# Extra idle TensorE matmuls in the SWA transpose phase, the gMLP turn loop and the second-half Y turns

A Trainium2 kernel in raw Bass, reviewed for correctness before it was run.

## The reference

~~~python
import math
import jax, jax.numpy as jnp
from jax import lax
import numpy as np
D_MODEL = 1024
BATCH = 1
SEQ = 1024
DEPTH = 1
CHUNK = 64
D_MIX = D_MODEL
W_GROUP = D_MIX // 4
GMLP_GROUPS = 4
GMLP_DG = W_GROUP // GMLP_GROUPS
GMLP_CHUNK = 128
DSA_HEADS = 4
DSA_HEAD_DIM = W_GROUP // DSA_HEADS
IDX_HEADS = 8
IDX_DIM = 32
DSA_TOPK = 256
DSA_QBLK = 128
POOL_GROUPS = 4
POOL_DG = W_GROUP // POOL_GROUPS
POOL_WINDOWS = (2, 4, 8, 16)
SWA_HEADS = 4
SWA_KV_HEADS = 2
SWA_HEAD_DIM = W_GROUP // SWA_HEADS
SWA_WINDOW = 128
REL_BUCKETS = 32
REL_MAX_DIST = 1024
D_FF = 2816
CONV_WIDTH = 3
EPS = 1e-6
NEG_INF = -1e30
IN_WIDTHS = (2 * W_GROUP,
             W_GROUP, W_GROUP, W_GROUP,
             IDX_HEADS * IDX_DIM, IDX_DIM, IDX_HEADS,
             W_GROUP,
             W_GROUP,
             SWA_KV_HEADS * SWA_HEAD_DIM,
             SWA_KV_HEADS * SWA_HEAD_DIM)
N_IN = (2 * W_GROUP + 3 * W_GROUP + IDX_HEADS * IDX_DIM + IDX_DIM + IDX_HEADS
        + W_GROUP + W_GROUP + 2 * SWA_KV_HEADS * SWA_HEAD_DIM)
kernel_name = "hybrid_parallel_mixer_streaming_encoder"
def _rms(x):
    xf = x.astype(jnp.float32)
    return (xf * lax.rsqrt(jnp.mean(xf * xf, axis=-1, keepdims=True) + EPS)).astype(x.dtype)
def rms_norm(x, g):
    return _rms(x) * g
def rel_bucket(rel):
    nb = REL_BUCKETS // 2
    max_exact = nb // 2
    ret = jnp.where(rel > 0, nb, 0)
    n = jnp.abs(rel)
    nf = jnp.maximum(n, 1).astype(jnp.float32)
    large = max_exact + (jnp.log(nf / max_exact) / math.log(REL_MAX_DIST / max_exact)
                         * (nb - max_exact)).astype(jnp.int32)
    large = jnp.minimum(large, nb - 1)
    return ret + jnp.where(n < max_exact, n, large)
def gmlp_mixer(z, ws, bs):
    bsz, seq = z.shape[:2]
    z = jax.nn.gelu(z)
    u, vv = z[..., :W_GROUP], z[..., W_GROUP:]
    vf = vv.reshape(bsz, seq, GMLP_GROUPS, GMLP_DG).astype(jnp.float32)
    mu = vf.mean(-1, keepdims=True)
    var = jnp.mean((vf - mu) ** 2, axis=-1, keepdims=True)
    vn = ((vf - mu) * lax.rsqrt(var + EPS)).astype(z.dtype)
    vn = vn.reshape(bsz, seq // GMLP_CHUNK, GMLP_CHUNK, GMLP_GROUPS, GMLP_DG)
    pos_chunk = jnp.arange(GMLP_CHUNK) // CHUNK
    mask = pos_chunk[:, None] >= pos_chunk[None, :]
    s = jnp.einsum('gij,bnjgd->bnigd', jnp.where(mask, ws, 0), vn) + bs.T[:, :, None]
    return u * s.reshape(bsz, seq, W_GROUP)
def dsa_mixer(q, k, v, qi, ki, wi, rel_tab):
    bsz, seq = q.shape[:2]
    topk = min(DSA_TOPK, seq // 4)
    nblk = seq // DSA_QBLK
    key_chunk = jnp.arange(seq) // CHUNK
    def to_blocks(a):
        return jnp.moveaxis(a.reshape(bsz, nblk, DSA_QBLK, *a.shape[2:]), 1, 0)
    def one_block(args):
        qi_b, wi_b, q_b, blk = args
        qpos = blk * DSA_QBLK + jnp.arange(DSA_QBLK)
        qchunk = qpos // CHUNK
        admissible = key_chunk[None, :] <= qchunk[:, None]
        dots = jnp.einsum('bqhd,bsd->bqhs', qi_b, ki).astype(jnp.float32) * (IDX_DIM ** -0.5)
        score = jnp.einsum('bqh,bqhs->bqs', wi_b.astype(jnp.float32) * (IDX_HEADS ** -0.5),
                           jax.nn.relu(dots))
        score = jnp.where(admissible[None], score, -jnp.inf)
        _, idx = lax.top_k(score, topk)
        valid = (idx // CHUNK) <= qchunk[None, :, None]
        k_sel = jax.vmap(lambda a, i: a[i])(k, idx)
        v_sel = jax.vmap(lambda a, i: a[i])(v, idx)
        bias = rel_tab[rel_bucket(idx - qpos[None, :, None])]
        logits = (jnp.einsum('bqhd,bqkhd->bqhk', q_b, k_sel).astype(jnp.float32)
                  * (DSA_HEAD_DIM ** -0.5) + jnp.moveaxis(bias, -1, 2).astype(jnp.float32))
        logits = jnp.where(valid[:, :, None, :], logits, NEG_INF)
        p = jax.nn.softmax(logits, axis=-1)
        return jnp.einsum('bqhk,bqkhd->bqhd', p.astype(v.dtype), v_sel)
    outs = lax.map(one_block, (to_blocks(qi), to_blocks(wi), to_blocks(q), jnp.arange(nblk)))
    return jnp.moveaxis(outs, 0, 1).reshape(bsz, seq, DSA_HEADS * DSA_HEAD_DIM)
def pool_mixer(z, w, scale):
    bsz, seq = z.shape[:2]
    zf = z.astype(jnp.float32)
    cs = jnp.cumsum(zf, axis=1)
    count = jnp.arange(1, seq + 1, dtype=jnp.float32)[:, None]
    outs = []
    for g, win in enumerate(POOL_WINDOWS):
        sl = slice(g * POOL_DG, (g + 1) * POOL_DG)
        c_g = cs[..., sl]
        lower = jnp.pad(c_g, ((0, 0), (win, 0), (0, 0)))[:, :seq]
        outs.append((c_g - lower) / jnp.minimum(count, win) - zf[..., sl])
    pooled = jnp.concatenate(outs, axis=-1).astype(z.dtype).reshape(bsz, seq, POOL_GROUPS, POOL_DG)
    y = jnp.einsum('bsgc,gcd->bsgd', pooled, w).reshape(bsz, seq, W_GROUP)
    return y * scale
def _shift_chunks(a, s):
    if s == 0:
        return a
    pad = [(0, 0)] * a.ndim
    pad[1] = (s, 0)
    return jnp.pad(a, pad)[:, :a.shape[1]]
def swa_mixer(q, k, v, sinks, rel_tab):
    bsz, seq = q.shape[:2]
    nc = seq // CHUNK
    nband = SWA_WINDOW // CHUNK
    gq = SWA_HEADS // SWA_KV_HEADS
    qc = q.reshape(bsz, nc, CHUNK, SWA_KV_HEADS, gq, SWA_HEAD_DIM)
    kc = k.reshape(bsz, nc, CHUNK, SWA_KV_HEADS, SWA_HEAD_DIM)
    vc = v.reshape(bsz, nc, CHUNK, SWA_KV_HEADS, SWA_HEAD_DIM)
    kb = jnp.concatenate([_shift_chunks(kc, s) for s in range(nband - 1, -1, -1)], axis=2)
    vb = jnp.concatenate([_shift_chunks(vc, s) for s in range(nband - 1, -1, -1)], axis=2)
    i = jnp.arange(CHUNK)[:, None]
    j = jnp.arange(nband * CHUNK)[None, :]
    rel = j - (nband - 1) * CHUNK - i
    bias = jnp.moveaxis(rel_tab[rel_bucket(rel)], -1, 0).reshape(
        SWA_KV_HEADS, gq, CHUNK, nband * CHUNK).astype(jnp.float32)
    logits = (jnp.einsum('bnqkgd,bnjkd->bnkgqj', qc, kb).astype(jnp.float32)
              * (SWA_HEAD_DIM ** -0.5) + bias)
    key_chunk = jnp.arange(nc)[:, None] - (nband - 1) + (jnp.arange(nband * CHUNK) // CHUNK)[None, :]
    logits = jnp.where((key_chunk >= 0)[None, :, None, None, None, :], logits, NEG_INF)
    sink = sinks.astype(jnp.float32).reshape(SWA_KV_HEADS, gq)[:, :, None, None]
    m = jnp.maximum(logits.max(-1, keepdims=True), sink)
    e = jnp.exp(logits - m)
    p = e / (e.sum(-1, keepdims=True) + jnp.exp(sink - m))
    out = jnp.einsum('bnkgqj,bnjkd->bnqkgd', p.astype(v.dtype), vb)
    return out.reshape(bsz, seq, SWA_HEADS * SWA_HEAD_DIM)
def conv_glu(h, w_up, conv_w, conv_b, w_down):
    a, gate = jnp.split(h @ w_up, 2, axis=-1)
    a = lax.conv_general_dilated(a, conv_w[:, None, :], window_strides=(1,),
                                 padding=((CONV_WIDTH - 1, 0),),
                                 dimension_numbers=('NWC', 'WIO', 'NWC'),
                                 feature_group_count=D_FF) + conv_b
    return (jax.nn.gelu(a) * gate) @ w_down
def setup_inputs(seed: int = 0) -> dict:
    key = jax.random.key(seed)
    ks = jax.random.split(key, 20)
    def nrm(k, shape, s):
        return jax.random.normal(k, shape, jnp.float32) * s
    return {
        "x": nrm(ks[0], (BATCH, SEQ, D_MODEL), 1.0),
        "c": nrm(ks[1], (BATCH, D_MODEL), 1.0),
        "w_ada": nrm(ks[2], (DEPTH, D_MODEL, 6 * D_MODEL), 0.5 * D_MODEL ** -0.5),
        "b_ada": nrm(ks[3], (DEPTH, 6 * D_MODEL), 0.01),
        "norm1_g": 1.0 + nrm(ks[4], (DEPTH, D_MODEL), 0.02),
        "norm2_g": 1.0 + nrm(ks[5], (DEPTH, D_MODEL), 0.02),
        "w_in": nrm(ks[6], (DEPTH, D_MODEL, N_IN), D_MODEL ** -0.5),
        "gmlp_ws": nrm(ks[7], (DEPTH, GMLP_GROUPS, GMLP_CHUNK, GMLP_CHUNK), GMLP_CHUNK ** -0.5),
        "gmlp_bs": 1.0 + nrm(ks[8], (DEPTH, GMLP_GROUPS, GMLP_CHUNK), 0.02),
        "pool_w": nrm(ks[9], (DEPTH, POOL_GROUPS, POOL_DG, POOL_DG), POOL_DG ** -0.5),
        "pool_scale": 0.5 + nrm(ks[10], (DEPTH, W_GROUP), 0.1),
        "swa_sinks": nrm(ks[11], (DEPTH, SWA_HEADS), 0.5),
        "rel_bias": nrm(ks[12], (REL_BUCKETS, DSA_HEADS + SWA_HEADS), 0.5),
        "mix_out_g": 1.0 + nrm(ks[13], (DEPTH, D_MIX), 0.02),
        "w_out": nrm(ks[14], (DEPTH, D_MIX, D_MODEL), D_MIX ** -0.5),
        "ffn_w_up": nrm(ks[15], (DEPTH, D_MODEL, 2 * D_FF), D_MODEL ** -0.5),
        "ffn_conv_w": nrm(ks[16], (DEPTH, CONV_WIDTH, D_FF), CONV_WIDTH ** -0.5),
        "ffn_conv_b": nrm(ks[17], (DEPTH, D_FF), 0.01),
        "ffn_w_down": nrm(ks[18], (DEPTH, D_FF, D_MODEL), D_FF ** -0.5),
        "final_g": 1.0 + nrm(ks[19], (D_MODEL,), 0.02),
    }
def reference(x, c, w_ada, b_ada, norm1_g, norm2_g, w_in, gmlp_ws, gmlp_bs, pool_w, pool_scale,
              swa_sinks, rel_bias, mix_out_g, w_out, ffn_w_up, ffn_conv_w, ffn_conv_b, ffn_w_down,
              final_g):
    bsz, seq, _ = x.shape
    offs = np.cumsum(IN_WIDTHS)[:-1].tolist()
    cond = jax.nn.silu(c)
    for l in range(DEPTH):
        mod = cond @ w_ada[l] + b_ada[l]
        sh1, sc1, g1, sh2, sc2, g2 = [m[:, None, :] for m in jnp.split(mod, 6, axis=-1)]
        h = rms_norm(x, norm1_g[l]) * (1.0 + sc1) + sh1
        z = h @ w_in[l]
        za, zq, zk, zv, zqi, zki, zwi, zc, zdq, zdk, zdv = jnp.split(z, offs, axis=-1)
        ya = gmlp_mixer(za, gmlp_ws[l], gmlp_bs[l])
        yb = dsa_mixer(zq.reshape(bsz, seq, DSA_HEADS, DSA_HEAD_DIM),
                       zk.reshape(bsz, seq, DSA_HEADS, DSA_HEAD_DIM),
                       zv.reshape(bsz, seq, DSA_HEADS, DSA_HEAD_DIM),
                       zqi.reshape(bsz, seq, IDX_HEADS, IDX_DIM), zki, zwi,
                       rel_bias[:, :DSA_HEADS])
        yc = pool_mixer(zc, pool_w[l], pool_scale[l])
        yd = swa_mixer(zdq.reshape(bsz, seq, SWA_HEADS, SWA_HEAD_DIM),
                       zdk.reshape(bsz, seq, SWA_KV_HEADS, SWA_HEAD_DIM),
                       zdv.reshape(bsz, seq, SWA_KV_HEADS, SWA_HEAD_DIM),
                       swa_sinks[l], rel_bias[:, DSA_HEADS:])
        y = _rms(jnp.stack([ya, yb, yc, yd], axis=2)).reshape(bsz, seq, D_MIX) * mix_out_g[l]
        x = x + g1 * (y @ w_out[l])
        h = rms_norm(x, norm2_g[l]) * (1.0 + sc2) + sh2
        x = x + g2 * conv_glu(h, ffn_w_up[l], ffn_conv_w[l], ffn_conv_b[l], ffn_w_down[l])
    return rms_norm(x, final_g)
_drawn_inputs = setup_inputs
def setup_inputs(seed=0):
    import zlib
    import numpy as np
    out = dict(_drawn_inputs(seed))
    spreads = {}
    factors = {'b_ada': 3.544,
     'norm1_g': 5.956,
     'norm2_g': 8.0,
     'gmlp_bs': 8.0,
     'swa_sinks': 8.0,
     'mix_out_g': 8.0,
     'ffn_conv_b': 8.0,
     'final_g': 2.83}
    for name, (base, spread) in spreads.items():
        noise = np.random.default_rng([zlib.crc32(name.encode()), seed]).standard_normal(out[name].shape)
        drawn = base * np.exp(spread * noise) if base else spread * noise
        out[name] = __import__('jax').numpy.asarray(drawn.astype(out[name].dtype))
    for name, factor in factors.items():
        out[name] = (out[name] * factor).astype(out[name].dtype)
    return out
~~~

## The kernel before

This version passed the check below.

Parts that the change does not touch are left out, as marked.

~~~python
from contextlib import ExitStack
import numpy as np
import concourse.bass as bass
from concourse import mybir
F32 = mybir.dt.float32
F32R = mybir.dt.float32r
F16 = mybir.dt.float16
I32 = mybir.dt.int32
U8 = mybir.dt.uint8
ALU = mybir.AluOpType
ACT = mybir.ActivationFunctionType
AX = mybir.AxisListType.X
P = 128
D = 1024
S = 1024
KD = D // P
NBLK = S // P
HALF = 512
HB = HALF // P
W = 256
DFF = 2816
NF = DFF // P
GROUPS = (8, 8, 6)
EPS = 1e-6
NEG = -1e30
IDX_HEADS, IDX_DIM = 8, 32
HEADS, HD = 4, 64
TOPK = 256
ROUNDS = TOPK // 8
DROP_BLOCK = 2
DROP_ROUNDS = (3 * P - TOPK) // 8
NO_KEY = -3.0e38
TAKEN = -3.4e38
TAKEN_BELOW = -3.2e38
U_QI, U_KIWI, U_Q, U_K, U_V, U_C, U_DQ, U_DK, U_DV, U_A = 0, 2, 3, 5, 7, 9, 11, 13, 14, 15
N_IN = 19
N_OUT = KD
N_FFN = 2 * NF + len(GROUPS) * KD
N_HALF = N_OUT + N_FFN
N_UNITS = N_IN + N_HALF
WI_COL = 32
TOP_BLOCKS = range(2, NBLK)
LATE_BLOCKS = range(HB, NBLK)
SEARCHES = (range(4, 6), range(6, 8))
SEARCH_STEPS = 35
BASE = 16512
# ... lines 47 to 55 left out
def build(nc, a, out):
    with ExitStack() as ctx:
        def at(name, shape, offset):
            return nc.alloc_sbuf_tensor_at(name, shape, F32, offset=BASE + offset)
        def sem(name):
            return ctx.enter_context(nc.semaphore(name))
        RA, RB, RC, RD, RE, RG, RH = 0, 65536, 98304, 131072, 155648, 163840, 180736
        RM = RH + 24576
# ... lines 64 to 139 left out
        def small(name, shape):
# ... lines 141 to 143 left out
            return t
        ident = small("ident", [P, P])
        ws_t = small("ws_t", [P, 4, P])
        pool_s = small("pool_s", [P, W])
# ... lines 148 to 186 left out
        ps = ctx.enter_context(nc.psum_tensor("ps", [P, 8, 512], F32))
# ... lines 188 to 191 left out
        f_dram = nc.dram_tensor("f_dram", (8, S + P), F32, kind="Internal")
        bias_rows = bass.AP(tensor=f_dram, offset=0, ap=[[1, P], [S + P, HEADS], [1, HALF]])
        qi_dram = nc.dram_tensor("qi_dram", (2, IDX_HEADS, IDX_DIM, S), F32, kind="Internal")
        qk_dram = nc.dram_tensor("qk_dram", (2, 2 * HEADS, HD, S), F32, kind="Internal")
# ... lines 196 to 274 left out
        swa_turned = sem("swa_turned")
        swa_probs = sem("swa_probs")
        swa_product = sem("swa_product")
        swa_out_ready = sem("swa_out_ready")
# ... lines 279 to 314 left out
        DOTS = dot_chunks()
# ... lines 316 to 329 left out
        N_SEQ = N_IN + 2 * N_HALF
        N_FIRST = 4
        DOT_UNIT = 5
        DOT_STEPS = len(DOTS) // IDX_HEADS
        FIN_BANKS = (4, 0)
        IDLE_BANK = 5
        FIRST_LATE = HEADS * HB
        U_POOL = 14
        GATE_BANKS = (2, 3, 6, 7)
        Y_BANKS = ((6, 7, 2, 3, 4, 5, 0, 1), (6, 7, 0, 1, 6, 7, 0, 1))
        Y_GROUPS = (0, 2, 3, 1)
        Y_ORDER = tuple(2 * m + i for m in Y_GROUPS for i in range(2))
        PAIRS = 2 * HB
        BEHIND = 2
        ADA_UNIT = 3
        EARLY = [b for b in TOP_BLOCKS if b not in LATE_BLOCKS]
        TOP_STEPS = N_IN - DOT_UNIT
# ... lines 347 to 372 left out
        def _(sp):
            sp.dma_start(cond[:], a["c"].partition_broadcast(P)).then_inc(c_loaded, 16)
            xs = a["x"].rearrange("(k p) s -> p k s", p=P)
            for i in range(4):
                sp.dma_start(x_sb[:, 2 * i:2 * i + 2], xs[:, 2 * i:2 * i + 2]).then_inc(x_loaded[i], 16)
                if i == 0:
                    sp.dma_start(rel[:], a["rel_bias"]).then_inc(rel_loaded, 16)
                    sp.dma_start(onehot[:], a["onehot"]).then_inc(rel_loaded, 16)
            for name, dst in (("b_ada", b_ada), ("norm_g", norm_g), ("ident", ident)):
                sp.dma_start(dst[:], a[name]).then_inc(first_params_loaded, 16)
            w = a["w"].rearrange("u p k c -> u p (k c)")
# ... lines 384 to 427 left out
            for b in range(2):
                sp.wait_ge(dsa_logits_ready, HEADS * (b + 1))
                load_queries(sp, b + 2)
            def loads(first, count, h):
                with sp.Fori(0, count // 2, 1) as i:
                    for j in range(2):
                        sp.wait_ge(w_lo_ready, first + j - 1 + 2 * i)
# ... lines 435 to 471 left out
        def _(pool):
# ... lines 473 to 569 left out
            for h in range(2):
                nb = half_base(h)
                def pairs(base, count):
                    with pool.Fori(0, count, 1) as i:
                        for j in (2, 3):
                            w_lo_unit((base + j) % 2, base + j + 1 + 2 * i)
# ... lines 576 to 586 left out
                for g, nf, nu, nd, f0 in group_bases(h):
                    F = 2 + NF * h + f0
# ... lines 589 to 611 left out
        def _(act):
# ... lines 613 to 640 left out
            act.activation(rms_x[:], ps[:, 4:6].rearrange("p b c -> p (b c)"), ACT.Copy).then_inc(rms_kept, 1)
            def split_tiles(t0, n0, count, tmp, hi_t, bias, after):
                for g in range(count):
                    act.wait_ge(norm_scaled, t0 + g + 1)
                    act.activation(r(hi_t(g)), tmp[:, g % 2], ACT.Identity, bias=bias(g)).then_inc(norm_hi, 1)
# ... lines 646 to 656 left out
            def relus(quad):
# ... lines 658 to 662 left out
                b = DOTS[i][0]
                if b + 2 < NBLK and DOTS[i + 1][0] != b:
                    stack_queries(b + 2)
            def pool_scale(row, sums, win):
# ... lines 667 to 772 left out
            def swa_probs_back(b, j):
# ... lines 774 to 777 left out
                if b == 0:
                    act.activation(swa_pt[:, j, 1::2], src[:, 1::2], ACT.Copy).then_inc(swa_probs, 1)
                else:
                    act.activation(swa_pt[:, j], src, ACT.Copy).then_inc(swa_probs, 1)
            gate_inputs(0)
            gate_inputs(1)
# ... lines 784 to 796 left out
            for h in range(2):
                nb = half_base(h)
                def exps(i):
                    b = i // 2
                    for e in range(2):
                        hd = 2 * (i % 2) + e
                        I = HEADS * b + hd
# ... lines 804 to 921 left out
                J = 4 * KD * h
# ... lines 923 to 964 left out
                for g, nf, nu, nd, f0 in group_bases(h):
                    F = 2 + NF * h + f0
                    if (h, g) == (0, 2):
                        for f in range(nf):
                            I = FIRST_LATE + 2 * f
# ... lines 970 to 981 left out
                        for k in range(KD):
                            I = FIRST_LATE + 2 * nf + k
# ... lines 984 to 1020 left out
        def _(dve):
            def vlink(ins):
                link(dve, dve_chain, ins)
            def add_squares(n0, count, ring, acc):
                for n in range(n0, n0 + count):
                    dve.wait_ge(squares_ready, n + 1)
                    dve.tensor_tensor(acc, acc, ring[:, n % 2], ALU.add).then_inc(squares_added, 1)
# ... lines 1028 to 1078 left out
            dve.wait_ge(params_loaded, 16 * 8)
            def split_tiles(t0, n0, count, make, tmp, lo_t, shift):
                if n0:
                    dve.wait_ge(norm_lo, n0)
                make(0).then_inc(norm_scaled, 1)
                for g in range(count):
                    if g + 1 < count:
                        if g >= 1:
                            dve.wait_ge(norm_lo, n0 + g)
# ... lines 1088 to 1104 left out
            def accumulate(quad):
                for i in range(4 * quad, 4 * quad + 4):
# ... lines 1107 to 1112 left out
                    else:
                        dve.wait_ge(scores_added, i)
                        dve.scalar_tensor_tensor(out=dst, in0=ps[:, 4 + i % 4, 0:n], scalar=wgt, in1=dst,
                                                 op0=ALU.mult, op1=ALU.add).then_inc(scores_added, 1)
                if h == IDX_HEADS - 1 and k0 + n == P * (b + 1):
                    dve.wait_ge(scores_added, 4 * quad + 4)
                    vlink(dve.memset(score[0:64, SC[b] + P * (b + 1) - 64:SC[b] + P * (b + 1)], -NO_KEY if b == DROP_BLOCK else NO_KEY))
# ... lines 1120 to 1220 left out
            for step in range(TOP_STEPS):
                if step < DOT_STEPS:
# ... lines 1223 to 1225 left out
                    accumulate(2 * step + 1)
                while step and taken < early_done[step]:
                    early_round()
                if taken == ROUNDS and step + 1 < TOP_STEPS:
                    search_for(9.0)
            dve.wait_ge(keys_counted, counted)
# ... lines 1232 to 1295 left out
            for h in range(2):
                nb = half_base(h)
                x2 = x2_of[h]
                def soft(i):
# ... lines 1300 to 1305 left out
                    for e in range(2):
                        hd = 2 * (i % 2) + e
                        I = HEADS * b + hd
# ... lines 1309 to 1320 left out
                    for e in range(2):
                        hd = 2 * (i % 2) + e
                        I = HEADS * b + hd
# ... lines 1324 to 1361 left out
                def y_scales(groups, roots):
# ... lines 1363 to 1365 left out
                    for m_ in groups:
                        dve.tensor_tensor(diag_y[:, m_], ident[:].unsqueeze(1).to_broadcast([P, HB, P]),
                                          y_scale[:, 4 * m_:4 * m_ + 4].unsqueeze(2).to_broadcast([P, HB, P]),
                                          ALU.mult).then_inc(y_diag_ready, 1)
# ... lines 1370 to 1383 left out
                if h == 0:
                    for k in range(NBLK + BEHIND + 1):
# ... lines 1386 to 1396 left out
                        if k == 1:
                            pool_outputs(1)
                        if k >= BEHIND + 2 and k % 2 == 0:
                            early_out((k - BEHIND - 2) // 2)
                        if k < 2:
# ... lines 1402 to 1453 left out
                    columns_beside_search(nb, 2 * KD, s0 - KD, 2.0)
                else:
                    root(2)
                    vlink(dve.memset(sum2[:], 0.0))
                    for g in range(KD):
                        column(nb + g, x2[:, g], 2 + g % 2, mod[:, 2 * KD + g:2 * KD + g + 1], (s0 - KD + g, g % 2))
                        if g == 0:
                            dve.wait_ge(rms_spread, 3)
                        final_norm(0, g)
                root(1 + 2 * h)
                dve.wait_ge(rms_spread, 2 + 2 * h)
                split_tiles(N1 + KD * h, n0 + KD, KD,
                            lambda g: dve.scalar_tensor_tensor(out=h2_t_of[h][:, g % 2], in0=x2[:, g],
                                                               scalar=scale_g[:, 1, g:g + 1], in1=ps[:, 6],
                                                               op0=ALU.mult, op1=ALU.mult),
                            h2_t_of[h], lambda g: (h2_lo[:, g], h2_hi[:, g]),
                            lambda g: mod[:, 3 * KD + g:3 * KD + g + 1])
                def up(f, w_row, u, done, between=None):
                    dve.wait_ge(conv_in_ready, f + 1)
                    dve.scalar_tensor_tensor(out=ps[:, u], in0=conv_in[:, u, 1:HALF + 1],
                                             scalar=conv_w[:, w_row, 1:2], in1=ps[:, u],
                                             op0=ALU.mult, op1=ALU.add).then_inc(conv_tap_added, 1)
                    dve.wait_ge(conv_tap_added, f + 1)
                    dve.scalar_tensor_tensor(out=ps[:, u], in0=conv_in[:, u, 0:HALF],
                                             scalar=conv_w[:, w_row, 0:1], in1=ps[:, u],
                                             op0=ALU.mult, op1=ALU.add).then_inc(conv_done, 1)
                    if between:
                        between()
                    dve.wait_ge(gelu_ready, f + 1)
                    dve.wait_ge(unit_done, done)
                    dve.wait_ge(act_lo_ready, f - 1)
                    dve.tensor_tensor(act_f[:, u], conv_t[:, u], ps[:, 4 + u], ALU.mult).then_inc(act_ready, 1)
                for g, nf, nu, nd, f0 in group_bases(h):
                    F = 2 + NF * h + f0
                    if h == 1:
                        with dve.Fori(0, nf // 2, 1) as i:
                            for u in range(2):
                                up(F + u + 2 * i, f0 + u + 2 * i, u, nu + 2 + 2 * u + 4 * i)
                        column_loop(nd, 5 * KD, s0 if g == 2 else 0)
                        continue
                    if g < 2:
                        for f in range(nf):
                            up(F + f, f0 + f, f % 2, nu + 2 + 2 * f, lambda: search_for(2.2))
                            search_for(4.6)
                        columns_beside_search(nd, 5 * KD, 0, 3.6)
                        continue
                    for f in range(nf):
                        I = FIRST_LATE + 2 * f
                        late_soft(I)
                        if f in (3, 5):
                            late_out(HB + (f - 3) // 2)
                        up(F + f, f0 + f, f % 2, nu + 2 + 2 * f, lambda: late_soft(I + 1))
                    assert next(pieces, None) is None
                    vlink(dve.memset(sum2[:], 0.0))
                    for k in range(KD):
                        if k < 4:
                            late_soft(FIRST_LATE + 2 * nf + k)
                        if k in (2, 6):
                            late_out(NBLK - 2 + (k - 2) // 4)
                        column(nd + k, x2[:, k], k % 2, mod[:, 5 * KD + k:5 * KD + k + 1], (s0 + k, k % 2), sq_bank(0, 2))
                        if k == 6:
                            scale_late_rows((0, 1))
            root(4)
            dve.wait_ge(rms_spread, 5)
            for g in range(KD):
                final_norm(1, g)
        @block.tensor
        def _(pe):
            for signal in (halo_in, halo_out, conv_in_ready, conv_done, gelu_ready, act_ready, act_hi_ready, act_lo_ready, conv_tap_added):
                pe.sem_inc(signal, 2)
            pe.sem_inc(residual_added, 2)
            def turn_over(count):
                for _ in range(count):
                    pe.matmul(ps[:, IDLE_BANK, 0:P], ident[:], ident[:], start=True, stop=True)
            def over_features(m, count, bank, sums, blocks=HB):
                if m:
                    turn_over(8)
                row_sums(count, bank, sums, blocks)
                if m:
                    turn_over(3)
                spread(m, bank, blocks)
                if m in (1, 3):
                    turn_over(11)
            def row_sums(count, bank, sums, blocks=HB):
                pe.wait_ge(squares_added, count)
                for t in range(blocks):
                    mm = pe.matmul(ps[:, bank, t:t + 1], sums[:, P * t:P * t + P], ones[:, 0:1], start=True, stop=True)
                mm.then_inc(mean_square, 1)
            def spread(m, bank, blocks=HB):
                pe.wait_ge(root_inverted, m + 1)
                for t in range(blocks):
                    tr = pe.transpose(ps[:, bank + t // HB, P * (t % HB):P * (t % HB) + P],
                                      root_r[:, t:t + 1].to_broadcast([P, P]), ident[:])
                tr.then_inc(rms_spread, 1)
            pe.wait_ge(consts_set, 3)
            pe.wait_ge(rel_loaded, 32)
            for i in range(3):
                last = pe.matmul(ps[0:8, i, 0:384], rel[:], onehot[:, 384 * i:384 * i + 384], start=True, stop=True)
            last.then_inc(bias_row_made, 1)
            over_features(0, KD, 4, sum_x, NBLK)
            pe.wait_ge(bias_row_out, 1)
            def first_units():
                for kk in range(KD):
                    pe.wait_ge(norm_lo, kk + 1)
                    for n in range(N_FIRST):
                        if kk == 0:
                            pe.wait_ge(w_lo_ready, n + 1)
                        hi_t, lo_t = w_of(n)
                        for bank, xh, xl in in_parts(n):
                            pe.matmul(ps[:, bank], r(hi_t[:, kk]), r(xh(kk)), start=(kk == 0), stop=False)
                            pe.matmul(ps[:, bank], r(hi_t[:, kk]), r(xl(kk)), start=False, stop=False)
                        for bank, xh, xl in in_parts(n):
                            mm = pe.matmul(ps[:, bank], r(lo_t[:, kk]), r(xh(kk)), start=False, stop=(kk == KD - 1))
                        if kk == KD - 1:
                            mm.then_inc(unit_done, 1)
            def gemm(slot, nk, parts, ready, *waits, tiles=None, beside=None, first=None, order=None):
                hi_t, lo_t = first or (w_hi[:, slot], w_lo[:, slot])
                pe.wait_ge(w_lo_ready, ready)
                for signal, val in waits:
                    pe.wait_ge(signal, val)
                for i, kk in enumerate(order or range(nk)):
                    last_k = i == nk - 1
                    if tiles:
                        pe.wait_ge(*tiles(i))
                    for bank, xh, xl in parts:
                        pe.matmul(ps[:, bank], r(hi_t[:, kk]), r(xh(kk)), start=(i == 0), stop=False)
                        pe.matmul(ps[:, bank], r(hi_t[:, kk]), r(xl(kk)), start=False, stop=False)
                    for bank, xh, xl in parts:
                        mm = pe.matmul(ps[:, bank], r(lo_t[:, kk]), r(xh(kk)), start=False, stop=last_k)
                    if beside and not last_k:
                        beside(kk)
                mm.then_inc(unit_done, 1)
            def in_parts(n):
                return [(bank_of(n) + i,
                         lambda kk, i=i: h_hi[:, kk, HALF * i:HALF * i + HALF],
                         lambda kk, i=i: h_lo[:, kk, HALF * i:HALF * i + HALF]) for i in range(2)]
            def dot(i):
                if i == 0:
                    pe.wait_ge(wi_scaled, 2)
                    pe.wait_ge(ki_lo_ready, 1)
                b, k0, n, h = DOTS[i]
                if h == 0:
                    pe.wait_ge(qi_loaded[b % 2], 48 * (b // 2))
                if i >= 4:
                    pe.wait_ge(scores_added, i - 3)
                pe.matmul(ps[:, 4 + i % 4, 0:n], r(qi_st[:, b % 2, h]), r(ki_st[:, k0:k0 + n]),
                          start=True, stop=True).then_inc(dots_done, 1)
            def v_turn(g, src):
                if g >= 3:
                    pe.wait_ge(v_out, g - 2)
                for t in range(HB):
                    blk = HB * (g % 2) + t
                    tr = pe.transpose(ps[:, 4 + g % 3, P * t:P * t + P], src[:, P * blk:P * blk + P], ident[:])
                tr.then_inc(v_turned, 1)
            first_units()
            for n in range(N_FIRST, N_IN):
                if n == DOT_UNIT:
                    pe.wait_ge(unit_out, N_FIRST)
                    for b in TOP_BLOCKS:
                        mm = pe.matmul(ps[:, 6, 8 * (b - 2):8 * (b - 2) + 8], kiwi[:, P * b:P * b + P],
                                       ident[:, WI_COL:WI_COL + IDX_HEADS], start=True, stop=True)
                    mm.then_inc(wi_turned, 1)
                step = n - DOT_UNIT
                gemm(n % 2, KD, in_parts(n), n + 1, (unit_out, n - 3 if n < N_FIRST + 2 else n - 1),
                     *([(qi_lo_ready, n - 3)] if n < N_FIRST + 2 else []),
                     beside=(lambda kk: dot(IDX_HEADS * step + kk)) if 0 <= step < DOT_STEPS else None, first=w_of(n))
                if 0 <= step < DOT_STEPS:
                    dot(IDX_HEADS * step + KD - 1)
                if n == U_A:
                    pe.wait_ge(scores_added, len(DOTS))
                    pe.wait_ge(unit_out, U_V + 2)
                    for g in range(4):
                        v_turn(g, stage[g // 2])
                if n == U_A + 1:
                    pe.wait_ge(unit_out, U_DV + 1)
                    for g in range(4, 6):
                        v_turn(g, stage[2])
            def gate_turn(b):
                if b >= 2:
                    pe.wait_ge(gm_out, b - 1)
                for t in range(4):
                    tr = pe.transpose(ps[:, 4 + b % 2, P * t:P * t + P], za_t[:, t, P * b:P * b + P], ident[:])
                tr.then_inc(gm_turned, 1)
            def swa_logits(b):
                c0 = P if b == 0 else 0
                if b >= 1:
                    pe.wait_ge(swa_biased, b)
                for h in (0, 2, 1, 3):
                    rows = slice(64 * (h // 2), 64 * (h // 2) + 64)
                    mm = pe.matmul(ps[:, 2 + h // 2, 2 * P * (h % 2) + c0:2 * P * (h % 2) + 2 * P],
                                   dq[rows, h % 2, P * b:P * b + P], dk[rows, P * (b - 1) + c0:P * (b + 1)],
                                   start=True, stop=True)
                mm.then_inc(swa_logits_ready, 1)
            def swa_turn(b, j):
                pe.wait_ge(swa_exp, HEADS * b + 2 * j + 2)
                pe.wait_ge(swa_probs, 2 * b + j)
                for hh in range(2):
                    for c in ([1] if b == 0 else [0, 1]):
                        at_ = P * (2 * hh + c)
                        tr = pe.transpose(ps[:, 6, at_:at_ + P], logit[:, b % 2, 2 * j + hh, P * c:P * c + P], ident[:])
                tr.then_inc(swa_turned, 1)
            def swa_values(b):
                cs = [1] if b == 0 else [0, 1]
                pe.wait_ge(swa_probs, 2 * b + 2)
                if b >= 1:
                    pe.wait_ge(swa_out_ready, b)
                for h in range(HEADS):
                    for c in cs:
                        mm = pe.matmul(ps[:, 7, HD * h:HD * h + HD],
                                       swa_pt[:, h // 2, 2 * (h % 2) + c], dv[:, b - 1 + c, HD * (h // 2):HD * (h // 2) + HD],
                                       start=(c == cs[0]), stop=(c == 1))
                mm.then_inc(swa_product, 1)
            def pooled(half):
                if half == 0:
                    pe.wait_ge(pool_ready, 1)
                    pe.wait_ge(pool_w_loaded, 16)
                else:
                    pe.wait_ge(pool_out_ready, half)
                for b in range(4 * half, 4 * half + 4):
                    for t in range(2):
                        at_ = W * (b % 2) + P * t
                        mm = pe.matmul(ps[:, (b // 2) % 2, at_:at_ + P], zc[t][:, 16 + P * b:16 + P * b + P],
                                       pool_w[:, t], start=True, stop=True)
                mm.then_inc(pool_done, 1)
            pe.wait_ge(unit_out, N_IN - 1)
            swa_logits(0)
            pe.wait_ge(unit_out, N_IN)
            for b in range(NBLK):
                gate_turn(b)
                if b == 3:
                    swa_logits(1)
            pe.wait_ge(v_out, 6)
            pe.wait_ge(gm_out, NBLK)
            def gating(g):
                if g == 0:
                    pe.wait_ge(consts_set, 4)
                    pe.wait_ge(swa_biased, NBLK)
                    pe.wait_ge(vn_ready, 1)
                if GATE_BANKS[g] == 6:
                    pe.wait_ge(swa_probs, 2 * NBLK)
                if GATE_BANKS[g] == 7:
                    pe.wait_ge(swa_out_ready, NBLK)
                pe.matmul(ps[:, GATE_BANKS[g]], ws_t[:, g], vn[:, :, 64 * g:64 * g + 64],
                          start=True, stop=True).then_inc(gate_done, 1)
            for h in range(2):
                def logits(i):
                    b, t = i // 2, i % 2
                    I = HEADS * b + 2 * t
                    n = P * (b + 1)
                    if I > 0:
                        pe.wait_ge(dsa_biased, I)
                    pe.wait_ge(k_loaded, 32)
                    pe.wait_ge(q_loaded[b % 2], 64 * (b // 2 + 1))
                    for e in range(2):
                        for part in range(2):
                            mm = pe.matmul(ps[:, 4 + e, 0:n], r(q_st[q_place(b)][:, part, 2 * t + e]),
                                           r(k_st[:, 2 * t + e, 0:n]), start=(part == 0), stop=(part == 1))
                        mm.then_inc(dsa_logits_ready, 1)
                def turn(i, e):
                    I = 2 * i + e
                    pe.wait_ge(dsa_exp, I + 1)
                    if I > 0:
                        pe.wait_ge(dsa_probs, I)
                    else:
                        pe.wait_ge(pool_out_ready, 2)
                    for t in range(i // 2 + 1):
                        tr = pe.transpose(ps[:, 1, P * t:P * t + P], logit4[:, I % 4, P * t:P * t + P], ident[:])
                    tr.then_inc(dsa_turned, 1)
                def values(i, e):
                    b, I = i // 2, 2 * i + e
                    hd = I % HEADS
                    pe.wait_ge(dsa_probs, I + 1)
                    if hd == 0 and b >= 1:
                        pe.wait_ge(dsa_out_ready, b)
                    for t in range(b + 1):
                        mm = pe.matmul(ps[:, 0, HD * hd:HD * hd + HD], p_t[:, e, t],
                                       v[:, t, HD * hd:HD * hd + HD], start=(t == 0), stop=(t == b))
                    mm.then_inc(dsa_product, 1)
                if h == 0:
                    for k in range(NBLK + BEHIND + 1):
                        d = k - BEHIND
                        if 1 <= k <= NBLK:
                            swa_values(k - 1)
                        if k < NBLK:
                            swa_turn(k, 0)
                        if k == 8:
                            gating(2)
                        if 0 <= d - 1 < PAIRS:
                            values(d - 1, 1)
                        if 0 <= d < PAIRS:
                            turn(d, 0)
                        if k == 8:
                            gating(3)
                        if k < NBLK:
                            swa_turn(k, 1)
                        if 0 <= d + 2 < PAIRS:
                            logits(d + 2)
                        if 0 <= d < PAIRS:
                            turn(d, 1)
                        if k + 2 < NBLK:
                            swa_logits(k + 2)
                        if 0 <= d < PAIRS:
                            values(d, 0)
                        if k < 2:
                            pooled(k)
                        if k == 7:
                            gating(0)
                            gating(1)
                n0, s0 = N1 + 16 * h, 2 * KD + 16 * h
                for i, g in enumerate(Y_ORDER):
                    if h == 0 and i == 0:
                        pe.wait_ge(gmlp_out, 4)
                    if h == 0 and i == 4:
                        pe.wait_ge(dsa_biased, FIRST_LATE)
                    if i == 6 or h == 1:
                        pe.wait_ge(dsa_out_ready, HB * (h + 1))
                    if h == 0:
                        pe.wait_ge(y_diag_ready, i // 2 + 1)
                    elif i < 4:
                        pe.wait_ge(y_scaled, i // 2 + 1)
                    else:
                        pe.wait_ge(y_scaled_act, i // 2 - 1)
                    if h == 1 and i in (2, 3):
                        pe.wait_ge(residual_added, 4 * KD - 1 + i)
                    if h == 1 and i >= 4:
                        pe.wait_ge(norm_lo, n0 + i - 3)
                    for t in range(4):
                        at_, rows = ps[:, Y_BANKS[h][i], P * t:P * t + P], y[:, HB * h + t, P * g:P * g + P]
                        if h == 0:
                            tr = pe.matmul(at_, rows, diag_y[:, i // 2, t], start=True, stop=True)
                        else:
                            tr = pe.transpose(at_, rows, ident[:])
                    tr.then_inc(y_turned, 1)
                def column_loop(base, J, nk, xh, xl, tiles=None, order=None):
                    with pe.Fori(0, KD // 2, 1) as i:
                        for j in range(2):
                            gemm((base + j) % 2, nk, [(2 + j, xh, xl)], base + j + 1 + 2 * i,
                                 (residual_added, J + j + 1 + 2 * i), tiles=tiles if j == 0 else None, order=order)
                nb = half_base(h)
                J = 4 * KD * h
                if h == 0:
                    pe.wait_ge(norm_lo, n0 + 4)
                    column_loop(nb, J, KD, lambda kk: y_hi[:, kk], lambda kk: y_lo[:, kk],
                                tiles=lambda kk: (norm_lo, n0 + kk + 1), order=Y_ORDER)
                else:
                    row_sums(3 * KD, FIN_BANKS[0], sum2)
                    for g in range(KD):
                        gemm((nb + g) % 2, KD, [(2 + g % 2, lambda kk: y_hi[:, kk], lambda kk: y_lo[:, kk])], nb + g + 1,
                             (residual_added, J + g + 1), tiles=(lambda kk: (norm_lo, n0 + kk + 1)) if g == 0 else None,
                             order=Y_ORDER)
                        if g == 0:
                            spread(2, FIN_BANKS[0])
                over_features(1 + 2 * h, s0, 6, sum2)
                def late_logits(I):
                    b, hd = I // HEADS, I % HEADS
                    n = P * (b + 1)
                    pe.wait_ge(dsa_biased, I)
                    if I == FIRST_LATE:
                        pe.wait_ge(residual_added, 2 + 3 * KD)
                    pe.wait_ge(q_loaded[b % 2], 64 * (b // 2 + 1))
                    for c in range(0, n, 512):
                        w_ = min(512, n - c)
                        for part in range(2):
                            mm = pe.matmul(ps[:, 2 + c // 512, 0:w_], r(q_st[q_place(b)][:, part, hd]),
                                           r(k_st[:, hd, c:c + w_]), start=(part == 0), stop=(part == 1))
                    mm.then_inc(dsa_logits_ready, 1)
                def late_turn(I, c):
                    b = I // HEADS
                    pe.wait_ge(dsa_exp, I + 1)
                    pe.wait_ge(dsa_probs, late_chunk(I, c))
                    for t in range(4 * c, min(4 * c + 4, b + 1)):
                        tr = pe.transpose(ps[:, 6, P * (t - 4 * c):P * (t - 4 * c) + P], logit_late[:, I % 3, P * t:P * t + P],
                                          ident[:])
                    tr.then_inc(dsa_turned, 1)
                def late_values(I, c):
                    b, hd = I // HEADS, I % HEADS
                    pe.wait_ge(dsa_probs, late_chunk(I, c) + 1)
                    if hd == 0 and c == 0:
                        pe.wait_ge(dsa_out_ready, b)
                    for t in range(4 * c, min(4 * c + 4, b + 1)):
                        mm = pe.matmul(ps[:, 7, HD * hd:HD * hd + HD], p_late[:, c, t - 4 * c], v[:, t, HD * hd:HD * hd + HD],
                                       start=(t == 0), stop=(t == b))
                    mm.then_inc(late_valued, 1)
                def first_up(nu, F):
                    pe.wait_ge(w_lo_ready, nu + 2)
                    pe.wait_ge(act_ready, F - 1)
                    if h == 1:
                        pe.wait_ge(final_ready, KD)
# ... lines 1842 to 1849 left out
                def beside_unit(k, kk):
                    I = FIRST_LATE + k
                    if kk == 0 and k < FIRST_LATE:
                        late_logits(I)
                    if kk == 1 and 3 <= k < FIRST_LATE + 3:
                        late_values(I - 3, 1)
                    if kk == 3 and 2 <= k < FIRST_LATE + 2:
                        late_turn(I - 2, 0)
                    if kk == (5 if k < 12 else 4) and 2 <= k < FIRST_LATE + 2:
                        late_turn(I - 2, 1)
                def after_unit(k):
                    if 2 <= k < FIRST_LATE + 2:
                        late_values(FIRST_LATE + k - 2, 0)
                for g, nf, nu, nd, f0 in group_bases(h):
                    F = 2 + NF * h + f0
# ... lines 1865 to 1940 left out
def kernel(x, c, w_ada, b_ada, norm1_g, norm2_g, w_in, gmlp_ws, gmlp_bs, pool_w, pool_scale,
# ... lines 1942 to 1947 left out
    arrays = {
# ... lines 1949 to 1955 left out
        "gm_b": np.asarray(gmlp_bs)[0].T,
        "ident": np.eye(P, dtype=np.float32),
        "ws_t": np.asarray(gmlp_ws)[0].transpose(2, 0, 1),
        "pool_w": pool_blocks(np.asarray(pool_w)[0]),
# ... lines 1960 to 1970 left out
    ins = {n: nc.dram_tensor(f"in_{n}", v.shape, F32, kind="ExternalInput").ap() for n, v in arrays.items()}
    out = nc.dram_tensor("out", (D, S), F32, kind="ExternalOutput").ap()
# ... lines 1973 to 1976 left out
~~~

## The change

The change fills TensorE waiting time with throwaway identity matmuls so that the array stays busy and its clock does not fall back. `turn_over` gains a bank argument. The sliding-window phase uses bank 6, shortly before the real transposes overwrite it, and the wait on `swa_probs` moves ahead of the filler so that the bank has been drained. The second half's Y turns get fillers in the idle bank 5. No result should change.

~~~diff
--- before.py
+++ after.py
@@ -1521,11 +1521,11 @@
         def _(pe):
             for signal in (halo_in, halo_out, conv_in_ready, conv_done, gelu_ready, act_ready, act_hi_ready, act_lo_ready, conv_tap_added):
                 pe.sem_inc(signal, 2)
             pe.sem_inc(residual_added, 2)
-            def turn_over(count):
+            def turn_over(count, bank=IDLE_BANK):
                 for _ in range(count):
-                    pe.matmul(ps[:, IDLE_BANK, 0:P], ident[:], ident[:], start=True, stop=True)
+                    pe.matmul(ps[:, bank, 0:P], ident[:], ident[:], start=True, stop=True)
             def over_features(m, count, bank, sums, blocks=HB):
                 if m:
                     turn_over(8)
                 row_sums(count, bank, sums, blocks)
@@ -1644,10 +1644,12 @@
                                    dq[rows, h % 2, P * b:P * b + P], dk[rows, P * (b - 1) + c0:P * (b + 1)],
                                    start=True, stop=True)
                 mm.then_inc(swa_logits_ready, 1)
             def swa_turn(b, j):
+                pe.wait_ge(swa_probs, 2 * b + j)
+                if b < 4:
+                    turn_over(4, 6)
                 pe.wait_ge(swa_exp, HEADS * b + 2 * j + 2)
-                pe.wait_ge(swa_probs, 2 * b + j)
                 for hh in range(2):
                     for c in ([1] if b == 0 else [0, 1]):
                         at_ = P * (2 * hh + c)
                         tr = pe.transpose(ps[:, 6, at_:at_ + P], logit[:, b % 2, 2 * j + hh, P * c:P * c + P], ident[:])
@@ -1680,8 +1682,9 @@
             pe.wait_ge(unit_out, N_IN)
             for b in range(NBLK):
                 gate_turn(b)
                 if b == 3:
+                    turn_over(12, 6)
                     swa_logits(1)
             pe.wait_ge(v_out, 6)
             pe.wait_ge(gm_out, NBLK)
             def gating(g):
@@ -1766,8 +1769,10 @@
                     if h == 0 and i == 4:
                         pe.wait_ge(dsa_biased, FIRST_LATE)
                     if i == 6 or h == 1:
                         pe.wait_ge(dsa_out_ready, HB * (h + 1))
+                    if h == 1 and i in (0, 2, 4):
+                        turn_over(5)
                     if h == 0:
                         pe.wait_ge(y_diag_ready, i // 2 + 1)
                     elif i < 4:
                         pe.wait_ge(y_scaled, i // 2 + 1)
~~~

## The check

The check is the build for the chip, then a run in the instruction-level simulator with its race detector on. The run must end, and the outputs must be finite and agree with the reference within bounds. The ways it can end:

A. it passes
B. a data race: two accesses to the same memory (SBUF, PSUM or DRAM) that nothing orders, a PSUM bank conflict among them
C. a semaphore race: a wait that different increments can meet, or an increment or clear that is not ordered with a wait and can change what the wait sees
D. deadlock or hang: instructions wait on each other for ever, whether the build finds the cycle, the simulator stops, or the run times out
E. NaN or inf turns up in an output or on the way
F. wrong values: finite, but they differ from the reference by more than the check allows
G. a read of memory that was never written or still holds another tile's data, or an access out of bounds
H. the build refuses the kernel: no space, an operand or instruction that the hardware rules do not allow, or a check of the builder such as low-precision accumulation
I. the chip stops the program with an error

## The review, before the run

The fillers read only `ident` and produce nothing that is used. The risk is therefore which PSUM bank they overwrite and whether that bank is drained. The Trainium skill's "PSUM — Partial Sum Buffer" says two engines on one bank and quadrant collide even at different columns, so bank ownership is what counts.

**swa_turn, bank 6.** `swa_turn(b, j)` now waits `swa_probs >= 2b + j`, then fills, then waits `swa_exp`. That count says ACT has copied the previous turn out of bank 6. For (0, 0) the wait is for 0, but `pe.wait_ge(v_out, 6)` and `pe.wait_ge(gm_out, NBLK)` have already passed. The filler writes columns 0:128. For b = 0 the turns write 128:256 and 384:512, and ACT reads only `src[:, 1::2]`. For b >= 1 the transposes overwrite the filler, in PE order. The same two waits are swapped, and neither depends on PE work after them, so no deadlock arises. Safe.

**turn_over(12, 6) at b == 3.** The last earlier user of bank 6 is `v_turn(5)`, since 4 + 5 % 3 = 6. The explicit `v_out >= 6` wait comes only after this loop. However, `gate_turn(0)` and `gate_turn(1)` already reuse banks 4 and 5 after `unit_out >= N_IN`. That needs v_out 4 and 5 to be implied there, and the sixth copy very probably follows on the same engine. `gate_turn(3)` has also waited `gm_out >= 2`. Probably safe, though the copies are in omitted lines.

**turn_over(5) in the Y turns, h == 1, i in (0, 2, 4), bank 5.** This place deserves the least trust.
- The filler runs after `pe.wait_ge(dsa_out_ready, 8)` and before the `y_scaled` and `residual_added` waits of that trip.
- Bank 5 was a gate bank (`ps[:, 4 + u]`). Its gate reads finish before the down product, so that use is closed.
- The last down columns of half 0 are `column(nd + k, x2[:, k], k % 2, ..., (s0 + k, k % 2), sq_bank(0, 2))`. The name and the two-slot index `k % 2` point to a ring of squares in PSUM, and a 512-wide fp32 square fills one bank.
- Elimination gives its place. Columns take banks 0 and 1, `late_logits` 2 and 3, `late_turn` 6 and `late_values` 7, so only 4 and 5 remain. That also explains why this group needs its own `sq_bank`.
- The odd squares, k = 7 among them, then sit in bank 5. They are written after the residual add and read by DVE when it adds them to `sum2`.

Ordering: `late_out(7)`, which should supply `dsa_out_ready` 8, is called on DVE at k == 6 before `column(6)`. It says nothing about columns 6 and 7. When PE finishes the k = 7 product, DVE still has that residual to add, and its square must still be written and read.

The counts agree. `residual_added` reaches 2 + 32 = 34 only after k = 7, and PE waits for 34 only at i = 3. The last square is number s0 + 7 = 23. Its release is `squares_added >= 24`, which PE first waits for in `row_sums(3 * KD, FIN_BANKS[0], sum2)`, after all eight Y turns. The fillers at i = 0, 2 and 4 all precede it. At i = 4 the wait for 34 has passed, but that still does not cover the square's write or read.

The first eight of the older bank 5 fillers in `over_features` also precede the wait on `squares_added`. They passed, so the default square ring must lie elsewhere. That fits bank 5 being idle in those phases and busy in this one.

If this holds, PE writes and the square's write and read are unordered on one bank. The identity could also land in columns 0:128 of the square and spoil `sum2`, but the race detector should speak first.

**Closed points.** Fillers increment no semaphore, so every count is unchanged. `start=True, stop=True` leaves no open group. Shapes and dtypes match the existing fillers. `Y_BANKS[1]` and `FIN_BANKS[0]` avoid bank 5.

The remaining doubt is that the body of `sq_bank` is not visible.

Chances: A 0.31, B 0.59, C 0.01, D 0.02, E 0.01, F 0.03, G 0.01, H 0.01, I 0.01.

Forecast: B

## The result

The version failed with a data race.

~~~text
PsumBankConflict: PSUM bank conflict (core 0): Activation WRITE(ps) and the earlier PE WRITE(ps) both use PSUM bank 5, partitions 0-31, and nothing orders them: the earlier instruction is PE instruction #3529 and engine Activation is only synchronized with PE instructions through #3511. Two engines may not access one 2048-byte PSUM bank within the same 32-partition quadrant at the same time, reads included and whether or not their bytes overlap (here partitions 0-127 on PE and 0-127 on Activation): the bank is one single-ported RAM per partition and the hardware does not arbitrate. On trn2 the NEFF runs to completion and NRT reports TRAINIUM_NC_ERROR_TYPE_PSUM_COLLISION (NRT_EXEC_COMPLETED_WITH_ERR, code 1004), a colliding read can return corrupted data and a colliding Activation or DVE write is mostly dropped; measured for every pairing of a PE write, an Activation read or write and a DVE read or write in one block, clean across quadrants and across banks. Order the two with a semaphore wait, or put them on different banks. (neuron-cc's scheduler fences such pairs, in a pass concourse does not run; Tile serializes the accesses to each PSUM bank.)
Prior Instruction I-9166 :  PE Matmult out=[dt.float32@ps_set+2560:[[4096, 128], [1, 128]]] in=[dt.float32@ident_133_set:[[128, 128], [1, 128]], dt.float32@ident_133_set:[[128, 128], [1, 128]]] start_tensor_calc=True stop_tensor_calc=True tile_size=(128, 128) tile_position=(0, 0) 
Current Instruction I-2650 : ACT Activation wait:S[residual_added]>=34 out=[dt.float32@ps_set+2560:[[4096, 128], [1, 512]]] in=[dt.float32@x2_0_63_set+3584:[[4096, 128], [1, 512]], 0, 0.03125, 0] func=ActivationFunctionType.Square  update:S[squares_ready]++1
~~~

## The repair

A later version passed the same check. Against the failing version:

~~~diff
--- before.py
+++ after.py
@@ -1765,19 +1765,19 @@
                 n0, s0 = N1 + 16 * h, 2 * KD + 16 * h
                 for i, g in enumerate(Y_ORDER):
                     if h == 0 and i == 0:
                         pe.wait_ge(gmlp_out, 4)
                     if h == 0 and i == 4:
                         pe.wait_ge(dsa_biased, FIRST_LATE)
                     if i == 6 or h == 1:
                         pe.wait_ge(dsa_out_ready, HB * (h + 1))
                     if h == 1 and i in (0, 2, 4):
-                        turn_over(5)
+                        turn_over(5, 3)
                     if h == 0:
                         pe.wait_ge(y_diag_ready, i // 2 + 1)
                     elif i < 4:
                         pe.wait_ge(y_scaled, i // 2 + 1)
                     else:
                         pe.wait_ge(y_scaled_act, i // 2 - 1)
                     if h == 1 and i in (2, 3):
                         pe.wait_ge(residual_added, 4 * KD - 1 + i)
                     if h == 1 and i >= 4:
~~~

## Why

**The fault.** The change adds these lines to the second half's Y turns:

`if h == 1 and i in (0, 2, 4):`
`turn_over(5)`

With no bank given, `turn_over` uses `IDLE_BANK`, which is 5. At this point in the kernel bank 5 is not idle. The last columns of half 0 still have a square to put there.

**What the message pins.** Both writes start at `ps_set+2560`, and 2560 / 512 = 5, so both are in bank 5. The Activation is a `Square` of `x2_0_63_set+3584`. Since 3584 / 512 = 7, its input is tile k = 7 of `x2`. The pass `column(nd + k, x2[:, k], k % 2, ..., (s0 + k, k % 2), sq_bank(0, 2))` runs k up to 7, and its odd squares take the second ring slot. The body of `sq_bank` is not shown; the message shows that this square is in bank 5.

**The order of events.**
- `residual_added` starts at 2 and gains 32 in half 0. The Activation waits for 34, so it follows the residual add of k = 7.
- That add needs PE's k = 7 product. This chain fits the message's statement that Activation is synchronized with PE through #3511.
- After that product PE enters the h = 1 Y turns. Its waits before the fillers of i = 0 and i = 2 are on `dsa_out_ready`, `y_scaled` and earlier events. None covers the k = 7 square.
- Nothing runs back from the later PE fillers to the Activation.

The count fits if #3511 is the last matmul of the k = 7 product and waits take no number. Trip i = 0 has 5 fillers and 4 transposes, i = 1 has 4 transposes, and i = 2 has 5 fillers. That is 18 instructions, and 3511 + 18 = 3529, the last filler of i = 2. This numbering is an inference.

It agrees with the code order. At i = 3 PE waits for `residual_added` 34, the same value the Activation waits for, so the i = 4 fillers had not been issued when PE stood at that wait. No wait shown orders those fillers with the square or its reader either. PE first waits for `squares_added` to cover the last square (s0 + 8 = 24 = `3 * KD`) in `row_sums(3 * KD, FIN_BANKS[0], sum2)`, after all eight turns. Conflicts at i = 0 or i = 4, or with the DVE read of the square, are not reported by the run.

**The repair.** One line does the work: `turn_over(5, 3)`. The last PE write shown to bank 3 in half 0 is the second chunk of `late_logits`, `ps[:, 2 + c // 512, 0:w_]`. PE itself waits `dsa_exp` in `late_turn` for every late head, and `dsa_out_ready` 8 stands before the filler. `Y_BANKS[1]` holds 6, 7, 0 and 1, and `FIN_BANKS[0]` is 4. The next visible user of bank 3 is PE's own gemm at `2 + g % 2`, which starts with `start=True` and overwrites the identity.

This is a cure and does not merely silence the check. The fillers leave the bank that Activation writes, and the repaired version passed. The instructions that read the late logits are in left-out lines, so the claim that bank 3 is drained rests on those waits and on the passing run.

**Not involved.** The swapped waits in `swa_turn`, its fillers in bank 6 and `turn_over(12, 6)` are unchanged in the passing version. The `bank` argument is harmless and is what the repair uses.

## On a chip

Harm on a chip is possible. The Trainium skill's "PSUM — Partial Sum Buffer" says that overlapping accesses by two engines to one bank and quadrant raise a collision error with status 1004, and that a colliding ScalarE write is mostly dropped; here that would corrupt the k = 7 square and so `sum2`. Whether the fillers and the square would overlap in time on silicon is not shown.

## The review in hindsight

The forecast was right, and the place named as least trusted is the one that failed. The deciding step was to doubt the name `IDLE_BANK` and allot the banks of the last half-0 columns: "Columns take banks 0 and 1, `late_logits` 2 and 3, `late_turn` 6 and `late_values` 7, so only 4 and 5 remain." With the ring index `k % 2` this put the square of k = 7 in bank 5, as the message confirms.

The second step was to test each wait before the fillers against that square. The review found that `dsa_out_ready` 8 says nothing about columns 6 and 7. It found that `residual_added` 34 is not waited for before i = 3 and does not cover the square. It found that `squares_added` 24 comes only after all the turns.

It also offered a reason why the older bank 5 fillers in `over_features` had passed, so that precedent did not count as proof. It did not say which engine writes the square; the message names Activation. That left the reasoning intact.

## What to carry to other kernels

When filler work is added to a new phase, list who uses the scratch bank in that phase; a bank called idle is idle only where it has been checked. For each wait before the filler, ask whether it covers the last write and the last read by other engines in that bank: a wait on the residual add does not cover the square computed from it. The Trainium skill's PSUM page makes the bank and quadrant the unit, so disjoint or throwaway columns are no defence. When another bank is chosen, check that the last write and read there by other engines are waited for, that no accumulation group is open in it (a filler with `start=True` clears the bank's written bits), and that the next user overwrites the filler and, if it is another engine, waits for it.
